# A change to a kernel

A Trainium2 kernel in raw Bass. Each change is traced through the code before it is run; then its result is given, and at the end why.

## The inputs

From the reference program:

~~~python
D_MODEL = 1024
BATCH = 1
SEQ = 512
DEPTH = 2
GRID_W = 64
CHUNK = 128
EPS = 1e-6
MIX_WIDTH = D_MODEL
RET_HEADS = 8
RET_DH = (MIX_WIDTH // 2) // RET_HEADS
RET_WIDTH = RET_HEADS * RET_DH
ROPE_BASE = 10000.0
NA_HEADS = 8
NA_DH = (MIX_WIDTH // 2) // NA_HEADS
NA_WIDTH = NA_HEADS * NA_DH
NA_WIN_R = 8
NA_WIN_C = 16
NA_QBLK = 16
AB_IN_DIM = 4 * RET_WIDTH + 3 * NA_WIDTH
SSD_INNER = 2 * D_MODEL
SSD_HEADDIM = 64
SSD_HEADS = SSD_INNER // SSD_HEADDIM
SSD_GROUPS = 4
SSD_HPG = SSD_HEADS // SSD_GROUPS
SSD_STATE = 128
SSD_CONV = 5
SSD_XBC = SSD_INNER + 2 * SSD_GROUPS * SSD_STATE
SSD_IN_DIM = SSD_INNER + SSD_XBC + 2 * SSD_HEADS
FFN_DIM = 2816
FFN_CONV = 3
N_EVEN = (DEPTH + 1) // 2
N_ODD = DEPTH // 2
CHUNK_2 = 64
N_MIXERS = 4
N_A = len(range(0, DEPTH, N_MIXERS))
N_B = len(range(1, DEPTH, N_MIXERS))
N_C = len(range(2, DEPTH, N_MIXERS))
N_D = len(range(3, DEPTH, N_MIXERS))
Q_BLOCK = 128
MLA_HEADS = 16
MLA_NOPE = 64
MLA_ROPE = 32
MLA_V = 64
def setup_inputs(seed=0):
    out = dict(first_inputs(seed))
    for name, value in second_inputs(seed + 1).items():
        if name != "x":
            out[name + "_2"] = value
    return out
def setup_inputs(seed=0):
    import zlib
    import numpy as np
    out = dict(_drawn_inputs(seed))
    spreads = {}
    factors = {'c_conv_b': 2.952,
     'norm_mix_2': 6.07,
     'norm_ffn_2': 3.682,
     'mla_q_norm_2': 8.0,
     'mla_kv_norm_2': 8.0,
     'mla_q_gain_2': 8.0,
     'mla_k_gain_2': 8.0,
     'mlstm_head_norm_2': 8.0}
    for name, (base, spread) in spreads.items():
        noise = np.random.default_rng([zlib.crc32(name.encode()), seed]).standard_normal(out[name].shape)
        drawn = base * np.exp(spread * noise) if base else spread * noise
        out[name] = __import__('jax').numpy.asarray(drawn.astype(out[name].dtype))
    for name, factor in factors.items():
        out[name] = (out[name] * factor).astype(out[name].dtype)
    return out
~~~

## The kernel

This version passes the check below. Parts that the changes do not touch are left out, as marked.

~~~python
import math
from contextlib import ExitStack
import numpy as np
import concourse.bass as bass
from concourse import mybir
F32 = mybir.dt.float32
F32R = mybir.dt.float32r
ALU = mybir.AluOpType
ACT = mybir.ActivationFunctionType
AX = mybir.AxisListType
P = 128
SEQ = 512
# ... lines 13 to 17 left out
BLOCK = 8 * P
# ... lines 19 to 42 left out
FIRST = {}
_at = 0
for _name, _n in STREAM:
    FIRST[_name] = _at
# ... lines 47 to 97 left out
class At:
    def __init__(self, base, r=None, step=4):
        self.base, self.r, self.step = base, r, step
    def __add__(self, k):
        return At(self.base + k, self.r, self.step)
    def half(self):
        return At(self.base // 2, self.r, self.step // 2)
    def quarter(self):
        return At(self.base // 4, self.r, self.step // 4)
    def value(self, mult=1, plus=0):
        b = self.base * mult + plus
        return b if self.r is None else self.r * (self.step * mult) + b
# ... lines 110 to 118 left out
def build(nc, A, stop=None):
    with ExitStack() as ctx:
        sems = {}
        def sem(name):
            if name not in sems:
                sems[name] = ctx.enter_context(nc.semaphore(name))
            return sems[name]
# ... lines 126 to 128 left out
        def place(name, n, dt=F32, at=None):
            if at is None:
                at = top[0]
                top[0] += (n + 7) // 8 * 8
            assert at + n <= words, (name, at, n, words)
            return nc.alloc_sbuf_tensor_at(name, [P, n], dt, offset=base_byte + 4 * at), at
        xT, _ = place("xT", KT * SEQ)
        wraw, w_at = place("wraw", 4 * BLOCK)
        wlo, _ = place("wlo", 4 * BLOCK, F32R, at=w_at)
        whi, _ = place("whi", 4 * BLOCK, F32R)
# ... lines 139 to 143 left out
        rstd, _ = place("rstd", SEQ)
# ... lines 145 to 150 left out
        over_hn, _ = place("over_hn", 2 * KT * SEQ, at=hn_at)
        cq_parts, _ = place("cq_parts", 6 * SEQ, F32R, at=m_at)
        over_a, _ = place("over_a", 4 * SEQ, at=a_at)
        quarter_lo, _ = place("quarter_lo", 7 * QUARTER, F32R, at=arena_at + MLP_TILES * SEQ + 4 * 2 * QUARTER)
        odd_lo, _ = place("odd_lo", QUARTER, F32R, at=sq_at + QUARTER)
        tok_hi, _ = place("tok_hi", 4 * 2 * QUARTER, F32R, at=arena_at + MLP_TILES * SEQ)
        tok_lo, _ = place("tok_lo", 4 * 2 * QUARTER, F32R, at=m_at)
# ... lines 158 to 172 left out
        def xt(m):
            return xT[:, m * SEQ:(m + 1) * SEQ]
        def mt(m):
            return mT[:, m * SEQ:(m + 1) * SEQ]
        def table_map(kind, at):
            out = {}
            for n, w in TABLES[kind]:
                out[n] = at
                at += w
# ... lines 182 to 204 left out
        def sp_load(sp, i):
            slot = i.base % 4
            sp.dma_start(wraw[:, slot * BLOCK:(slot + 1) * BLOCK],
                         A["w"][bass.ds(i.value(), 1), :, :] if i.r is not None else A["w"][i.base:i.base + 1])\
                .then_inc(sem(f"w_loaded{slot}"), 16)
# ... lines 210 to 278 left out
        def act_split(act, i):
            if i.base >= NBLOCKS:
                return
            slot = i.base % 4
            act.wait_ge(sem(f"w_loaded{slot}"), i.quarter().value(16, 16))
            act.activation(whi[:, slot * BLOCK:(slot + 1) * BLOCK], wraw[:, slot * BLOCK:(slot + 1) * BLOCK],
                           ACT.Copy).then_inc(sem("w_hi"), 1)
        def act_split_quarter(act, i, q):
            at = i % 4 * BLOCK + q * 2 * P
            act.wait_ge(sem(f"w_loaded{i % 4}"), i // 4 * 16 + 16)
            ins = act.activation(whi[:, at:at + 2 * P], wraw[:, at:at + 2 * P], ACT.Copy)
            if q == 3:
                ins.then_inc(sem("w_hi"), 1)
        def dve_split_quarter(dve, i, q):
            at = i % 4 * BLOCK + q * 2 * P
            dve.wait_ge(sem("w_hi"), i + 1)
            ins = dve.tensor_tensor(wlo[:, at:at + 2 * P], wraw[:, at:at + 2 * P], whi[:, at:at + 2 * P], ALU.subtract)
            if q == 3:
                ins.then_inc(sem("w_lo"), 1)
        def dve_split(dve, i):
            if i.base >= NBLOCKS:
                return
            slot = i.base % 4
# ... lines 302 to 310 stand in the diff
                ins.then_inc(sem("w_lo"), 1)
        def low_home(i):
            for f in range(2):
                n = i.base - FIRST[f"mlp_up{f}"] - PLAIN + 2
                if i.r is None and n in (0, 1):
                    return quarter_lo[:, 2 * n * QUARTER:(2 * n + 2) * QUARTER]
            at = i.base % 4 * BLOCK
            return wlo[:, at:at + BLOCK]
        def w_parts(i, c, n=P):
            at = (i.base % 4) * BLOCK + c
            return whi[:, at:at + n], low_home(i)[:, c:c + n]
        def three(pe, out, w, a, start, stop):
            (wh, wl), (ah, al) = w, a
# ... lines 324 to 332 left out
                  ("mix2", 0), ("ffn2", 0), ("mix2", 8), ("ffn2", 8)]
        POSTED = (1, 2, 3, 4)
        def act_rsqrt(act, src, dst, scale, eps, done, lo=0, hi=P, power=-0.5):
            act_order(act, act.activation(dst, src, ACT.Ln, bias=const(eps, lo, hi), scale=scale))
            act.activation(dst, dst, ACT.Exp, scale=power).then_inc(sem(done), 1)
        X_PIECES = (0, 2, 4)
        def act_norm(act, n):
            g, g0 = NORM_G[n]
            for m in range(KT):
                if n == 0:
                    if m == 0:
                        act.wait_ge(sem("moved0"), 32)
                    elif m in X_PIECES:
# ... lines 346 to 361 stand in the diff
                if m == 5 and n > 4:
                    act_split(act, At(FIRST[UP_OF[n]] + 2))
        def act_square(act, m):
            act.activation(mt(m), xt(m), ACT.Square).then_inc(sem("norm_sq"), 1)
        def dve_low(dve, n, m):
            g, g0 = NORM_G[n]
            dve.wait_ge(sem("norm_hi"), 8 * n + m + 1)
            dve.scalar_tensor_tensor(out=hn_parts(m)[1], in0=xt(m), scalar=col(g, g0 + m), in1=hn_parts(m)[0],
                                     op0=ALU.mult, op1=ALU.subtract).then_inc(sem("hn_ready"), 1)
        def dve_norm_sum(dve, n, lo, hi):
            for m in range(lo, hi):
                dve.wait_ge(sem("norm_sq"), 8 * n + m + 1)
                ins = dve.tensor_tensor(mt(0), mt(0), mt(m), ALU.add)
# ... lines 375 to 378 left out
        def pe_norm_sum(pe, n):
# ... lines 380 to 382 left out
            pe.matmul(bank[4][:, :], ones, mt(0), start=True, stop=True).then_inc(sem("norm_sum"), 1)
        def act_norm_rstd(act, n, power=-0.5):
            act.wait_ge(sem("norm_sum"), n + 1)
            act_rsqrt(act, bank[4][:, :], rstd[:, :], 1.0 / DM, EPS, "norm_rstd", power=power)
        def act_first_split(act, name, norm):
            if norm == 0:
                act_split(act, At(FIRST[name] + 2))
            if norm not in POSTED:
                for m in range(KT):
                    act_square(act, m)
            act_split(act, At(FIRST[name] + 3))
            act_norm_rstd(act, norm)
        def dve_first_split(dve, name, norm):
            if norm in POSTED:
                dve_norm_sum(dve, norm, 1, 3)
                dve_split(dve, At(FIRST[name] + 3))
                dve_norm_sum(dve, norm, 3, KT)
                return
            dve_split(dve, At(FIRST[name] + 2))
            dve_norm_sum(dve, norm, 1, KT)
# ... lines 403 to 414 left out
        def act_next(act, name, m):
            n = AHEAD.get(name, next_block)(m)
            if n is not None:
                act_split(act, (n if m.r is not None else At(n)) + FIRST[name])
# ... lines 419 to 422 left out
        def dve_scaled(dve, name, m, norm, out, done, scale=None, view=None, hi=P):
            wait_up(dve, name, m)
            if m.base == 0:
                dve.wait_ge(sem("norm_rstd"), norm + 1)
            src, by = bank[m.base % 4][0:hi, :], rstd[0:hi, :]
# ... lines 428 to 434 left out
        def pe_up(pe, name, norm, segments, between=None):
            b0 = FIRST[name]
            first = 3 if norm in POSTED else 2
            pe_up_first(pe, b0, norm, (0, 0, 1) if norm in POSTED else (0, 3) if norm else (0, 2))
# ... lines 439 to 441 left out
            for lo, hi, read, more in segments:
# ... lines 443 to 445 left out
                for m in tiles(pe, max(lo, first), hi):
# ... lines 447 to 450 left out
                    for k in range(KT):
                        mm = three(pe, bank[m.base % 4][:, :], w_parts(i, k * P), hn_parts(k), k == 0, k == KT - 1)
                        if m.r is None and m.base == first and k == (1 if norm in POSTED else 3):
                            pe_norm_sum(pe, norm)
# ... lines 455 to 457 left out
        def pe_up_first(pe, b0, norm, lags):
            def weights(b):
                pe.wait_ge(sem("w_lo"), b0 + b + 1 + extra(b0))
            for s in range(KT + max(lags[-1], 1)):
                for b, lag in enumerate(lags):
                    if lag:
                        continue
                    if s < KT:
                        if s == 0:
                            weights(b)
                        if b == 0:
                            pe.wait_ge(sem("norm_hi"), 8 * norm + s + 1)
                        (wh, wl), high = w_parts(At(b0 + b), s * P), hn_parts(s)[0]
                        pe.matmul(bank[b][:, :], wh, high, start=s == 0, stop=False)
                        pe.matmul(bank[b][:, :], wl, high, start=False, stop=False)
                for b, lag in enumerate(lags):
                    k = s - max(lag, 1)
                    if not 0 <= k < KT:
                        continue
                    if b == 0:
                        pe.wait_ge(sem("hn_ready"), 8 * norm + k + 1)
                    if lag:
# ... lines 480 to 486 stand in the diff
                                       stop=k == KT - 1)
                    if k == KT - 1:
                        mm.then_inc(sem("w_used"), 1)
        TOKENS = "tokens"
        def pe_tokens(pe, name, lo, read):
            for i in range(4):
                b = FIRST[name] + lo + i
                pe.wait_ge(sem("w_lo"), b + 1 + extra(FIRST[name]))
                for t in range(NT):
                    if i == 0:
                        pe.wait_ge(sem(read), lo - 3 + t)
                    for x in range(2):
                        k = 2 * i + x
                        a = [part[:, t * P:(t + 1) * P] for part in hn_parts(k)]
# ... lines 501 to 504 left out
        def pe_columns(pe, n, out):
            pe.wait_ge(sem("norm_rstd"), n + 1)
            for t in range(NT):
                mm = pe.transpose(out[:, t:t + 1], rstd[0:1, t * P:(t + 1) * P], ident[0:1, 0:1])
# ... lines 509 to 522 left out
        def act_high(act, name, k):
# ... lines 524 to 528 left out
            act.activation(ahi[:, c:c + SEQ], src(k), ACT.Copy).then_inc(sem("a_hi"), 1)
# ... lines 530 to 533 left out
        def split_at(name, K, k):
            return k.r is not None or {"c_out": 2, "ml_out": 1}.get(name, 0) <= k.base < K - 1
        def act_down(act, name, K, begun):
            b0 = FIRST[name]
            for lo, hi in ((0, 4), (4, K - 2), (K - 2, K)):
                for k in tiles(act, lo, hi):
                    if lo or k.base >= begun:
                        act_high(act, name, k)
                    if split_at(name, K, k):
                        act_split(act, k + (b0 + 2))
        def dve_down(dve, name, K, begun):
            b0 = FIRST[name]
            for lo, hi in ((0, 4), (4, K - 2), (K - 2, K)):
                for k in tiles(dve, lo, hi):
                    if lo or k.base >= begun:
                        dve_low_part(dve, name, k)
                    if name == "c_out" and (k.r is not None or k.base < K - 2):
                        dve_gained(dve, k + 2)
                    if split_at(name, K, k):
# ... lines 553 to 555 left out
        def pe_down(pe, name, K, d, free):
            b0 = FIRST[name]
            order = BANKS_FREED.get(name, (4, 5, 6, 7, 0, 1, 2, 3))
            def part(k, m):
# ... lines 560 to 562 left out
            last = K - 1 if d < 4 else K - 2
            for lo, hi in ((2, last),) if name in FIRST_ROWS else ((0, 1), (1, last)):
                for k in tiles(pe, lo, hi):
                    pe.wait_ge(sem("a_lo"), k.value(1, A0[name] + 1))
                    pe.wait_ge(sem("w_lo"), k.value(1, b0 + 1 + extra(b0)))
                    for m in order if lo == 0 else range(KT):
                        if lo == 0:
                            free(pe, m)
                        mm = part(k, m)
                    mm.then_inc(sem("w_used"), 1)
            skew = K - 1 - last
            for s in range(KT + 2 * skew):
# ... lines 575 to 578 left out
                if skew and s < KT:
                    mm = part(At(K - 2), s)
                    if s == KT - 1:
                        mm.then_inc(sem("w_used"), 1)
                if s >= 2 * skew:
                    m = s - 2 * skew
                    part(At(K - 1), m).then_inc(sem("down_done" if m < KT - 1 else "w_used"), 1)
# ... lines 586 to 608 left out
        def wait_down(eng, name, K, d, m):
            if m < KT - 1:
                eng.wait_ge(sem("down_done"), 7 * d + m + 1)
            else:
                eng.wait_ge(sem("w_used"), FIRST[name] + K + extra(FIRST[name]))
        HALF = SEQ // 2
        HALVES = (0, HALF)
        def post_squares(c):
            return bank[c // HALF][:, c:c + HALF]
        def post_sq(m):
            return over_hn[:, m * SEQ:(m + 1) * SEQ]
        def act_post(act, name, K, d):
            act_split(act, At(FIRST[name] + K + 1))
# ... lines 622 to 628 stand in the diff
        def pe_post(pe, d):
            for c in HALVES:
                pe.wait_ge(sem("post_scaled"), 2 * d + (2 if c else 1))
                for m in (KT - 2, 0, KT - 1):
                    if m == 0:
                        pe.wait_ge(sem("post_added"), d + 1)
                    else:
                        pe.wait_ge(sem("post_sq"), 8 * d + m + 1)
                    mm = pe.matmul(post_squares(c), ones, post_sq(m)[:, c:c + HALF], start=m == KT - 2, stop=m == KT - 1)
                mm.then_inc(sem("post_sum"), 1)
            pe.wait_ge(sem("post_rstd"), 2 * d + 1)
            pe_busy(pe, bank[0], 5)
# ... lines 641 to 646 stand in the diff
            dve.tensor_scalar(mt(0), bank[0][:, :], col(g, g0), None, ALU.mult).then_inc(sem("post_scaled"), 1)
            dve.wait_ge(sem("post_scaled"), 2 * d + 1)
            for m in range(1, KT - 2):
                dve.wait_ge(sem("post_sq"), 8 * d + m + 1)
                ins = dve.tensor_tensor(post_sq(0), post_sq(0), post_sq(m), ALU.add)
                if m < KT - 3:
                    dve_order(dve, ins)
# ... lines 654 to 675 stand in the diff
                                             op0=ALU.mult, op1=ALU.mult).then_inc(sem("post_unit"), 1)
                dve_low(dve, d + 1, m - 2)
# ... lines 678 to 684 stand in the diff
                if m < KT:
                    wait_down(dve, name, K, d, m)
                    dve.tensor_tensor(xt(m), xt(m), bank[m][:, :], ALU.add).then_inc(sem("x_ready"), 1)
                if m >= 1 and d < 7:
                    dve_low(dve, d + 1, m - 1)
                if m == 3:
                    dve_split(dve, At(FIRST[name] + K + 1))
        D_OF = {"ab_out": (0, 8), "down0": (1, 22), "c_out": (2, 16), "down1": (3, 22),
                "mla_o": (4, 8), "mlp_down0": (5, 32), "ml_out": (6, 8), "mlp_down1": (7, 32)}
        A0 = {}
        taken = 0
        for name_, (_, k_) in D_OF.items():
            A0[name_] = taken
# ... lines 698 to 721 left out
        def dve_ffn_up(dve, f):
            b0 = FIRST[f"up{f}"]
            for lo, hi in ((0, 4), (4, 40), (40, 44)):
                for m in tiles(dve, lo, hi):
# ... lines 726 to 738 left out
                    dve.scalar_tensor_tensor(out=c[:, 1:SEQ], in0=u[:, 0:SEQ - 1], scalar=col("fw", m + 132 * f),
                                             in1=c[:, 1:SEQ], op0=ALU.mult, op1=ALU.add).then_inc(sem("ffn_left"), 1)
                    dve.wait_ge(sem("ffn_left"), m.value(1, 44 * f + 1))
                    dve.scalar_tensor_tensor(out=c[:, 0:SEQ - 1], in0=u[:, 1:SEQ], scalar=col("fw", m + (132 * f + 88)),
                                             in1=c[:, 0:SEQ - 1], op0=ALU.mult, op1=ALU.add).then_inc(sem("ffn_conv"), 1)
# ... lines 744 to 748 left out
        def pe_ffn_up(pe, f, norm):
            pe_up(pe, f"up{f}", norm, [(2, 4, None, 0), (4, 44, "ffn_u", 44 * f - 3)])
# ... lines 751 to 794 left out
        def block_raw(f, n, q):
            i = first_pair(f) + 2 * n + (q in ("a21", "a22"))
            a = i % 4 * BLOCK + (q in ("a12", "a22")) * QUARTER
            return wraw[:, a:a + QUARTER]
        def wait_block(eng, f, n, second):
            i = first_pair(f) + 2 * n + second
            eng.wait_ge(sem(f"w_loaded{i % 4}"), i // 4 * 16 + 16)
        def quarter_hi(f, q, n):
            freed, half = {"a11": (4, 0), "s1": (4, 1), "a12": (5, 0), "s2": (5, 1), "s3": (2, 0), "s4": (2, 1),
                           "a22": (3, n % 2)}[q]
            a = (FIRST[f"mlp_up{f}"] + freed) % 4 * BLOCK + half * QUARTER
            return whi[:, a:a + QUARTER]
# ... lines 807 to 825 left out
        def pool_pairs(pool, f):
# ... lines 827 to 833 left out
            for m in range(MLP_TILES):
                pool.wait_ge(sem("mlp_hidden"), relu_done(f, m))
                pool.tensor_tensor(tile(m), tile(m), rstd[:, :], ALU.mult).then_inc(sem("sum_pool"), 1)
        def act_mlp_up(act, f):
            name, norm = f"mlp_up{f}", 5 + 2 * f
            g, g0 = NORM_G[norm]
# ... lines 840 to 842 left out
            def token_high(t):
# ... lines 844 to 847 left out
                act.activation(tok_hi[:, token(t)], mT[:, token(t)], ACT.Copy).then_inc(sem("sum_copied"), 1)
            def high(q, n):
# ... lines 850 to 859 left out
                act.activation(quarter_hi(f, q, n), src, ACT.Copy).then_inc(sem("w_hi"), 1)
            def copy_z(n):
# ... lines 862 to 866 left out
                act.activation(pair_bank(n, "z"), pair_bank(n, "x"), ACT.Copy).then_inc(sem("sum_copied"), 1)
# ... lines 868 to 879 left out
            def copy_w(n):
# ... lines 881 to 883 left out
                act.activation(w_copy(n), pair_bank(n, "w"), ACT.Copy).then_inc(sem("sum_copied"), 1)
            for m in range(PLAIN):
                if m == 0:
                    for j in range(KT):
                        act_square(act, j)
                    act_split(act, At(FIRST[name] + 3))
                    for j in range(4):
                        ins = act.activation(over_a[:, j * SEQ:(j + 1) * SEQ], xt(j), ACT.Copy, scale=col(g, g0 + j))
                    ins.then_inc(sem("sum_copied"), 1)
                    act_norm_rstd(act, norm, -1.0)
# ... lines 894 to 909 left out
            for n in range(PAIRS):
# ... lines 911 to 927 left out
                else:
                    act_split(act, At(FIRST[f"mlp_down{f}"]))
# ... lines 930 to 939 left out
            act_split(act, At(FIRST[f"mlp_down{f}"] + 1))
# ... lines 941 to 946 left out
        def dve_mlp_up(dve, f):
            name, norm = f"mlp_up{f}", 5 + 2 * f
            g, g0 = NORM_G[norm]
            def tokens(t):
# ... lines 951 to 955 left out
                if t == "t4":
                    dve.wait_ge(sem("sum_dve"), summed(f, "t2"))
                    dve.wait_ge(sem("norm_sum"), norm + 1)
                for j in range(4):
                    less = over_a[:, j * SEQ + HALF_N:(j + 1) * SEQ] if t == "t3" else mT[:, token("t1" if t == "t2" else "t2", j)]
                    ins = dve.scalar_tensor_tensor(out=mT[:, token(t, j)], in0=xt(4 + j)[:, half], scalar=col(g, g0 + 4 + j),
# ... lines 962 to 969 left out
            def block_sum(q, n):
# ... lines 971 to 979 left out
                a, b, op = {"s1": (block_raw(f, n, "a21"), block_raw(f, n, "a22"), ALU.add),
# ... lines 981 to 984 left out
            def low(q, n):
                dve.wait_ge(sem("w_hi"), split(f, q, n))
                src = sum_raw(q) if q in SUM_AT else block_raw(f, n, q)
                dve.tensor_tensor(quarter_low(q, n), src, quarter_hi(f, q, n), ALU.subtract).then_inc(sem("w_lo"), 1)
            def sum_w(n):
                dve.wait_ge(sem("w_used"), used(f, "s2", n))
                dve.wait_ge(sem("sum_copied"), w_copied(f, n))
                dve.tensor_tensor(pair_bank(n, "w"), pair_bank(n, "z"), w_copy(n), ALU.add).then_inc(sem("sum_dve"), 1)
            def sum_c(n):
                dve.wait_ge(sem("w_used"), used(f, "s3", n))
                dve.tensor_tensor(pair_tile(n, 1, 1), pair_bank(n, "z"), w_copy(n), ALU.add).then_inc(sem("sum_dve"), 1)
            for m in range(PLAIN):
                if m == 0:
                    dve_first_split(dve, name, norm)
# ... lines 999 to 1054 left out
        def pe_mlp_up(pe, f, norm):
            pe_up(pe, f"mlp_up{f}", norm, [(2, 4, None, 0), (4, PLAIN, "mlp_relu", 32 * f - 3)])
# ... lines 1057 to 1098 left out
        def dve_softplus(dve, k, y, t, stages=(0, 1, 2, 3)):
# ... lines 1100 to 1103 left out
            if 1 in stages:
                dve.wait_ge(sem("sp_exp"), k + 1)
                dve.tensor_scalar(w, u, 1.0, None, ALU.add).then_inc(sem("sp_w"), 1)
# ... lines 1107 to 1113 left out
            if 3 in stages:
                dve_order(dve, dve.tensor_tensor(l, l, c, ALU.add))
                dve.scalar_tensor_tensor(out=y, in0=y, scalar=0.0, in1=l, op0=ALU.max, op1=ALU.add)\
# ... lines 1117 to 1143 left out
        def pe_softmax(pe, n0, items, soft, turned, turn_banks, first, before, hook, begun, part=None, turn_ahead=False):
            N = len(items)
            lo, hi = part or (0, N + 3)
            def turn(n):
# ... lines 1148 to 1151 left out
                for e in range(2):
                    pe.wait_ge(sem("item_normed"), 2 * (n0 + n) + e + 1)
                    out, at = turn_at(turn_banks, n, e, w)
                    for c in range(0, w, P):
                        mm = pe.transpose(out[:, at + c:at + c + P], soft(n, e)[:, c:c + P], ident)
# ... lines 1157 to 1180 left out
        def act_softmax(act, n0, items, soft, turned, turn_banks, hook, part=None):
            N = len(items)
            lo, hi = part or (0, N + 3)
            for n in range(lo, hi):
                if 0 <= n - 2 < N:
# ... lines 1186 to 1190 left out
                    if 2 * w <= SEQ:
                        ins = act.activation(turned(m)[:, 0:2 * w], bank[turn_banks(m)[0]][:, 0:2 * w], ACT.Copy)
                    else:
                        for e in range(2):
                            ins = act.activation(turned(m)[:, e * w:e * w + w], bank[turn_banks(m)[e]][:, 0:w], ACT.Copy)
# ... lines 1196 to 1203 left out
        def dve_softmax(dve, n0, items, soft, ready, hook, part=None):
            N = len(items)
            lo, hi = part or (0, N + 1)
            for n in range(lo, hi):
                if n < N:
# ... lines 1209 to 1213 left out
                    for e in range(2):
                        dve.wait_ge(sem("item_scored"), 2 * (n0 + n) + (2 if it["shared"] else e + 1))
                        ins = dve.tensor_tensor_reduce(out=soft(n, e)[:, 0:w], in0=it["score"][e], in1=it["bias"][e],
                                                       scale=1.0, scalar=NEG, op0=ALU.add, op1=ALU.max,
# ... lines 1218 to 1324 left out
        def act_turn_values(act):
            for i in range(4):
                act.wait_ge(sem("na_banked"), i + 1)
                act.activation(vs_na[:, 2 * i * SEQ:(2 * i + 1) * SEQ], bank[6 + i % 2][:, :], ACT.Copy)\
# ... lines 1329 to 1332 left out
        def dve_rotary(dve, n, parts=(0, 1, 2)):
# ... lines 1334 to 1342 left out
            if 2 in parts:
                dve.wait_ge(sem("rot_sin"), n + 1)
                dve.tensor_tensor(x, x, t, ALU.add).then_inc(sem("rot_done"), 1)
# ... lines 1346 to 1429 left out
        def act_retention(act):
            for j in range(4):
# ... lines 1432 to 1439 left out
                act.activation(tile(RV + j), bank[2 + j % 2][:, :], ACT.Copy).then_inc(sem("ret_out"), 1)
# ... lines 1441 to 1453 left out
        def gn_dve(dve, n):
            for j, s in gn_steps(n):
                y = tile(RV + j)
                if s == 3:
                    dve.wait_ge(sem("gn_rstd"), j + 1)
                    dve.wait_ge(sem("ret_gate"), j + 1)
                    dve_order(dve, dve.tensor_tensor(y, y, rstd[:, :], ALU.mult))
                    dve.scalar_tensor_tensor(out=y, in0=y, scalar=col("gn_g", j), in1=tile(RG + j), op0=ALU.mult,
                                             op1=ALU.mult).then_inc(sem("gn_done"), 1)
        def gn_act(act, n):
            for j, s in gn_steps(n):
                if s == 0:
                    act.wait_ge(sem("gn_mean"), j + 1)
                    act.activation(tile(RV + j), bank[4][:, :], ACT.Copy).then_inc(sem("gn_centered"), 1)
                if s == 2:
# ... lines 1469 to 1471 left out
                    act_rsqrt(act, bank[4][:, :], rstd[:, :], 1.0, EPS, "gn_rstd")
# ... lines 1473 to 1502 left out
        def na_collect(act, n):
            if n % 4 == 3:
                j = n // 4
                act.wait_ge(sem("item_valued"), n + 1)
                act.activation(tile(NV + j).rearrange("p (r c) -> p c r", r=ROWS),
                               bank[6 + j % 2][:, :].rearrange("p (c r) -> p c r", r=ROWS), ACT.Copy)\
                    .then_inc(sem("na_out"), 1)
        def pool_na_tables(pool):
# ... lines 1511 to 1519 left out
            for h in range(8):
                if h in (4, 6):
                    pool.wait_ge(sem("ret_scored"), 8 * (h // 2))
                for v, shift in enumerate((16, 8, 0)):
                    a = NA_BIAS + h * RPB_READ + shift * 15
                    pool.tensor_tensor(wide(na_table(h, v), [8, SPAN], [1, ROWS]),
                                       wide(arena[:, a:a + 1], [15, SPAN], [1, ROWS]),
                                       wide(ab["namask"][:, v * 256:v * 256 + 1], [8, SPAN], [1, ROWS]), ALU.add)\
# ... lines 1528 to 1536 left out
        def pe_na(pe, part):
# ... lines 1538 to 1544 left out
            pe_softmax(pe, 0, NA_ITEMS, na_soft, na_turned, na_turn_banks, na_first, na_before, hook, 0, part, turn_ahead=True)
        def act_na(act, part):
# ... lines 1547 to 1552 left out
            act_softmax(act, 0, NA_ITEMS, na_soft, na_turned, na_turn_banks, hook, part)
        def dve_na(dve, part):
# ... lines 1555 to 1562 left out
            dve_softmax(dve, 0, NA_ITEMS, na_soft, ready, hook, part)
# ... lines 1564 to 1623 left out
        def ssd_th(j):
            return mt(6 + j % 2)
# ... lines 1626 to 1643 left out
        def act_c_up(act):
# ... lines 1645 to 1648 left out
            for lo, hi in C_SPANS:
                for m in c_tiles(act, lo, hi):
# ... lines 1651 to 1663 left out
                    if lo == 9 and m.base == 12:
                        act.wait_ge(sem("gates_turned"), 3)
                        act.activation(bias_s, bank[7][:, 0:256], ACT.Copy).then_inc(sem("gates_small"), 1)
# ... lines 1667 to 1672 left out
        def dve_c_up(dve):
            def taps(m, between=None):
                c, u = cbuf(m), ubuf(m)
                dve.wait_ge(sem("c_center"), m.value())
                for i, (tap, s) in enumerate(((1, -1), (0, -2), (3, 1), (4, 2))):
# ... lines 1678 to 1680 left out
                    dve.scalar_tensor_tensor(out=o, in0=a, scalar=col("cw", m + (24 * tap - 1)), in1=o, op0=ALU.mult,
                                             op1=ALU.add).then_inc(sem("c_conv" if i == 3 else "c_tap"), 1)
# ... lines 1683 to 1706 left out
        def dve_z(dve, j):
# ... lines 1708 to 1710 left out
            dve.tensor_tensor(ssd_z(j), bank[5][:, :], rstd[:, :], ALU.mult).then_inc(sem("ssd_z"), 1)
        def dve_dt(dve, m):
            if m == 0:
                dve.wait_ge(sem("c_read"), 1)
                dve_order(dve, dve.tensor_scalar(ssd_dt, ssd_dt, col("dtb", 0, 0, 64), None, ALU.add))
# ... lines 1716 to 1727 left out
        def act_dt(act, m):
# ... lines 1729 to 1736 left out
            if m == 7:
                act.wait_ge(sem("gates_turned"), 1)
                act.activation(la_s, bank[5][:, 0:256], ACT.Copy).then_inc(sem("gates_small"), 1)
            if m == 9:
                act.wait_ge(sem("gates_turned"), 2)
                act.activation(ssd_cs[0:32, :], bank[6][0:32, :], ACT.Copy).then_inc(sem("cs_row"), 1)
                act.activation(ssd_cs[32:64, :], bank[6][32:64, :], ACT.Copy, scale=-1.0).then_inc(sem("cs_row"), 1)
# ... lines 1744 to 1768 left out
        def pool_decays(pool):
            pool.wait_ge(sem("cs_row"), 2)
            pool.dma_start(A["cs"], ssd_cs).then_inc(sem("rows_stored"), 16)
            def raised(h):
# ... lines 1773 to 1777 left out
                for d, out in enumerate((ssd_raised(h), ssd_back(h))):
                    ins = pool.tensor_tensor(out.rearrange("p (t j) -> p t j", t=NT),
                                             ssd_row(h, d).rearrange("p (t j) -> p t j", t=NT),
                                             wide(ssd_bias(h, 0, d), [64, NT], [0, P]), ALU.add)
# ... lines 1782 to 1790 left out
            def added(j):
# ... lines 1792 to 1794 left out
                if j % 4:
                    pool.tensor_tensor(ssd_squares(1), ssd_squares(1), ssd_squares(0), ALU.add).then_inc(sem("squares_added"), 1)
# ... lines 1797 to 1877 left out
        def act_copy_x(act, g, i):
# ... lines 1879 to 1881 left out
            act.activation(ssd_x(3 - i), bank[4][:, :], ACT.Copy).then_inc(sem("ssd_x"), 1)
        def act_ssd(act):
# ... lines 1884 to 1912 left out
            for q in range(64):
                if q % 4 == 0:
                    act_split(act, At(Z0 + q // 4 + 3))
# ... lines 1916 to 1930 left out
            act_split(act, At(FIRST["c_out"] + 3))
# ... lines 1932 to 1937 left out
        def dve_ssd(dve):
            def skip(j):
                y = tile(XC + j)
                dve.wait_ge(sem("ssd_valued"), 4 * (j + 1))
                dve.scalar_tensor_tensor(out=y, in0=y, scalar=col("dskip", j), in1=bank[6 + j % 2][:, :], op0=ALU.mult,
                                         op1=ALU.add).then_inc(sem("ssd_y"), 1)
# ... lines 1944 to 2009 left out
        def mla_rq(j):
            return sq[:, 0:SEQ] if j % 2 == 0 else rstd[:, :]
# ... lines 2012 to 2021 left out
        latent_rstd = mt(6), mt(7)
# ... lines 2023 to 2026 left out
        def latent_sq(m):
            return mt(7) if m == 2 else sq[:, (m % 3 % 2) * SEQ:(m % 3 % 2 + 1) * SEQ]
# ... lines 2029 to 2060 left out
        def act_latent_high(act, i):
            a, b, _, n = RMS[i]
            for m in range(a, b):
                act.wait_ge(sem("mla_hn"), m + 1)
                act.activation(latent_parts(m)[0], tile(32 + m), ACT.Copy).then_inc(sem("mla_hi"), 1)
# ... lines 2066 to 2084 left out
        def dve_rope_key(dve, stage):
# ... lines 2086 to 2090 left out
            else:
                dve_rotate(dve, krope(), 1, "krope")
                dve.wait_ge(sem("krope"), 3)
                dve.tensor_tensor(krope(), krope(), mla_sin(1), ALU.add).then_inc(sem("krope"), 1)
# ... lines 2095 to 2118 left out
        def pe_mla_proj(pe):
# ... lines 2120 to 2129 left out
            def project(i):
# ... lines 2131 to 2138 left out
                for k in range(kt):
                    if UNITS[i][0] == "v":
                        t = UNITS[i][1] % NT * P
                        w, a = [part[:, t:t + P] for part in latent_parts(k0 + k)], w_parts(At(b), k * SEQ, SEQ)
# ... lines 2143 to 2177 left out
        def act_mla_proj(act):
# ... lines 2179 to 2182 left out
            def read(i):
# ... lines 2184 to 2186 left out
                if kind == "rope":
                    act.activation(q_rope(j), src[:, :], ACT.Copy, scale=col("qgr")).then_inc(sem("rope_read"), 1)
# ... lines 2189 to 2192 left out
                elif kind == "q":
                    act.activation(q_plain(j), src[:, :], ACT.Copy, scale=col("qgn"))
# ... lines 2195 to 2197 left out
                else:
                    a = j % NT * DM + j // NT * SEQ
                    act.activation(vs_mla[:, a:a + SEQ], src[:, :], ACT.Copy).then_inc(sem("proj_read"), 1)
# ... lines 2201 to 2205 left out
            for i in range(len(UNITS) + 2):
                if i < len(UNITS):
                    read(i)
                if i in MLA_SPLITS:
                    act_split(act, mla_split(i))
# ... lines 2211 to 2214 left out
                if i == 13:
# ... lines 2216 to 2218 left out
                    act.activation(q_minus, q_scale, ACT.Copy, scale=-1.0).then_inc(sem("q_scaled"), 1)
# ... lines 2220 to 2225 left out
        def pool_mla(pool):
            for s in range(16):
# ... lines 2228 to 2233 left out
                pool.tensor_tensor(pair_squares(s), pair_squares(s), other, ALU.add).then_inc(sem("pair_sq"), 1)
# ... lines 2235 to 2246 left out
        def dve_mla_proj(dve):
            def rope(g):
# ... lines 2249 to 2253 left out
                dve.tensor_tensor(q_turned_rope(g), q_rope(g), mla_sin(i), ALU.add).then_inc(sem("q_built"), 1)
# ... lines 2255 to 2284 left out
        def mla_collect(act, j):
            act.wait_ge(sem("item_valued"), len(NA_ITEMS) + j // 2 * 8 + 7 + j % 2)
            act.activation(over_hn[:, j * SEQ:(j + 1) * SEQ], bank[4 + j % 2][:, :], ACT.Copy).then_inc(sem("mla_out"), 1)
        def pe_mla_step(pe, s):
# ... lines 2289 to 2311 left out
            def turn(n):
# ... lines 2313 to 2320 left out
                for e in range(2):
                    pe.wait_ge(sem("item_normed"), 2 * (n0 + n) + e + 1)
                    out, at = turn_at(mla_turn_banks, n, e, w)
# ... lines 2324 to 2509 left out
        def dve_ml_weights(dve):
# ... lines 2511 to 2513 left out
            dve.tensor_tensor(w_s.rearrange("p (t g) -> p t g", t=NT), cv, gv, ALU.add).then_inc(sem("ml_w"), 1)
# ... lines 2515 to 2535 left out
        def act_ml_gates(act, m):
# ... lines 2537 to 2544 left out
            if m == 6:
                for i, dst in enumerate((g_s, f_s)):
                    act.wait_ge(sem("gates_turned"), i + 1 + 3)
                    act.activation(dst, bank[4 + i][:, 0:144], ACT.Copy).then_inc(sem("gates_small"), 1)
            if m == 7:
                act.wait_ge(sem("gates_turned"), 3 + 3)
                act.activation(ml_c, bank[6][0:NGATE, :], ACT.Copy, scale=-1.0).then_inc(sem("ml_c"), 1)
            if m == 8:
                act.wait_ge(sem("gates_turned"), 4 + 3)
                act.activation(c_s, bank[7][:, 0:144], ACT.Copy, scale=-1.0).then_inc(sem("gates_small"), 1)
        def pool_ml(pool):
# ... lines 2556 to 2573 left out
            def squares(h):
                pool.wait_ge(sem("group_sq"), 2 * h + 2 + 16)
                pool.tensor_tensor(sq[:, 0:SEQ], sq[:, 0:SEQ], sq[:, SEQ:2 * SEQ], ALU.add).then_inc(sem("squares_added"), 1)
# ... lines 2577 to 2709 left out
        def dve_ml(dve):
# ... lines 2711 to 2717 left out
            def clamp(n):
# ... lines 2719 to 2721 left out
                dve.tensor_scalar(ml_clamped(n), bc_ml[:, h * SEQ + t * P:h * SEQ + (t + 1) * P],
                                  w_s[:, t * 4 + h:t * 4 + h + 1], CAP, ALU.add, ALU.min).then_inc(sem("ml_clamped"), 1)
            def gate_read(j):
                m = At(ML_O + j)
                wait_up(dve, "ml_in", m)
                dve.tensor_tensor(tile(16 + j), bank[0][:, :], rstd[:, :], ALU.mult).then_inc(sem("ml_read"), 1)
# ... lines 2728 to 2809 left out
        def act_out(act, name):
            d, K = D_OF[name]
# ... lines 2812 to 2816 left out
        def dve_out(dve, name):
            d, K = D_OF[name]
# ... lines 2819 to 2823 left out
        def pe_out(pe, name):
            d, K = D_OF[name]
# ... lines 2826 to 2828 left out
        def _(sp):
# ... lines 2830 to 2841 left out
            for m in range(KT):
                sp.wait_ge(sem("x_ready"), 56 + m + 1)
                sp.dma_start(A["out"][m * P:(m + 1) * P, :], xt(m)).then_inc(sem("out_stored"), 16)
            sp.wait_ge(sem("out_stored"), 16 * KT)
        @block.gpsimd
        def _(pool):
# ... lines 2848 to 2856 left out
            pool.wait_ge(sem("x_ready"), 8)
# ... lines 2858 to 2863 left out
            pool.wait_ge(sem("x_ready"), 24)
# ... lines 2865 to 3049 left out
~~~

## The check

Each version is built for the chip and then run in the instruction-level simulator with its race detector on. The run must end, and the outputs must be finite and agree with the reference within bounds. A version can fail by a data race, a semaphore race, a deadlock, NaN or inf, wrong values, a read of memory that it has not written, or a refusal by the build. The simulator fills memory that was never written with NaN and refuses most reads of bytes that still belong to an earlier tile. The race detector takes semaphore waits and drains, with what follows from them, as order. Queue order serves between TensorE's matmuls and transposes, except in the row-tile case below; on another engine it does not order a compute instruction's write after an earlier compute instruction's read, whatever the distance. It also counts as data races, when nothing orders them, two engines on one PSUM bank and 32-partition quadrant, reads included; two matmuls from different row tiles of one tiling mode into one bank and quadrant; and two Pool instructions in which different Q7 cores both read or both write the same 16 partitions, the cores being counted from each operand's start partition. A wait on an engine's compute instruction covers its earlier compute instructions. Most reads of SBUF or PSUM bytes last written under another tensor's name are refused, padding included.

## Change 1, to the kernel above

~~~diff
--- before.py
+++ after.py
@@ -302,9 +302,17 @@
             dve.wait_ge(sem("w_hi"), i.value(1, 1 + extra(i.base)))
             dve.tensor_tensor(low_home(i), wraw[:, slot * BLOCK:(slot + 1) * BLOCK],
                               whi[:, slot * BLOCK:(slot + 1) * BLOCK], ALU.subtract).then_inc(sem("w_lo"), 1)
-        def dve_split_half(dve, i, part):
+        def act_split_half(act, i, part):
             at = i.base % 4 * BLOCK + part * (BLOCK // 2)
-            dve.wait_ge(sem("w_hi"), i.base + 1)
+            act.wait_ge(sem(f"w_loaded{i.base % 4}"), i.base // 4 * 16 + 16)
+            act.activation(whi[:, at:at + BLOCK // 2], wraw[:, at:at + BLOCK // 2], ACT.Copy)\
+                .then_inc(sem("w_hi" if part else "post_split"), 1)
+        def dve_split_half(dve, i, part, d):
+            at = i.base % 4 * BLOCK + part * (BLOCK // 2)
+            if part:
+                dve.wait_ge(sem("w_hi"), i.base + 1)
+            else:
+                dve.wait_ge(sem("post_split"), d + 1)
             ins = dve.tensor_tensor(wlo[:, at:at + BLOCK // 2], wraw[:, at:at + BLOCK // 2], whi[:, at:at + BLOCK // 2],
                                     ALU.subtract)
             if part:
@@ -346,16 +354,17 @@
                         act.wait_ge(sem(f"moved{X_PIECES.index(m)}"), 16)
                 else:
                     if n in POSTED and m == 0:
-                        act.wait_ge(sem("post_unit"), 10 * n - 8)
+                        act.wait_ge(sem("post_unit"), POST_UNITS * (n - 1) + 2)
                         act.activation(hn_parts(0)[0][:, 0:HALF], xt(0)[:, 0:HALF], ACT.Copy, scale=col(g, g0))
                     act.wait_ge(sem("x_ready"), 8 * (n - 1) + m + 1)
                 if n in POSTED and m == 0:
                     act.activation(hn_parts(0)[0][:, HALF:SEQ], xt(0)[:, HALF:SEQ], ACT.Copy, scale=col(g, g0))\
                         .then_inc(sem("norm_hi"), 1)
-                    act_square(act, 0)
                     continue
                 act.activation(hn_parts(m)[0], xt(m), ACT.Copy, scale=col(g, g0 + m)).then_inc(sem("norm_hi"), 1)
                 if n in POSTED:
+                    if m == 1:
+                        act_square(act, 0)
                     act_square(act, m)
                 if n == 0 and m == 1 or n > 4 and m == 2:
                     act_split(act, At(FIRST[UP_OF[n]] + 1))
@@ -480,7 +489,7 @@
                         if k == 0:
                             weights(b)
                             if norm in POSTED:
-                                pe.wait_ge(sem("post_unit"), 10 * norm - 7 + b)
+                                pe.wait_ge(sem("post_unit"), post_unit(norm - 1, b))
                         mm = three(pe, bank[b][:, :], w_parts(At(b0 + b), k * P), hn_parts(k), k == 0, k == KT - 1)
                     else:
                         mm = pe.matmul(bank[b][:, :], w_parts(At(b0 + b), k * P)[0], hn_parts(k)[1], start=False,
@@ -622,7 +631,8 @@
             for m in range(KT):
                 wait_down(act, name, K, d, m)
                 act.activation(post_sq(m), bank[m][:, :], ACT.Square).then_inc(sem("post_sq"), 1)
-            act_split(act, At(FIRST[name] + K + 2))
+            act_split_half(act, At(FIRST[name] + K + 2), 0)
+            act_split_half(act, At(FIRST[name] + K + 2), 1)
             for c in HALVES:
                 act.wait_ge(sem("post_sum"), 2 * d + (1 if c == 0 else 2))
                 act_rsqrt(act, post_squares(c), rstd[:, c:c + HALF], 1.0 / DM, EPS, "post_rstd")
@@ -641,6 +651,9 @@
         def pe_busy(pe, out, n):
             for _ in range(n):
                 pe.matmul(out[:, 0:2 * P], ones, base_t[:, 0:2 * P], start=True, stop=True)
+        POST_UNITS = 12
+        def post_unit(d, m):
+            return POST_UNITS * d + 4 + m + 1
         def dve_post(dve, name, K, d, g, g0):
             dve_split(dve, At(FIRST[name] + K + 1))
             dve.wait_ge(sem("post_sq"), 8 * d + 1)
@@ -654,22 +667,19 @@
                 else:
                     ins.then_inc(sem("post_added"), 1)
             dve.tensor_scalar(mt(1), bank[1][:, :], col(g, g0 + 1), None, ALU.mult).then_inc(sem("post_scaled"), 1)
-            dve_split_half(dve, At(FIRST[name] + K + 2), 0)
+            for part in range(2):
+                dve_split_half(dve, At(FIRST[name] + K + 2), part, d)
+            dve.wait_ge(sem("post_scaled"), 2 * d + 2)
             for i, c in enumerate(HALVES):
                 dve.wait_ge(sem("post_rstd"), 2 * d + i + 1)
-                y, x = mt(0)[:, c:c + HALF], xt(0)[:, c:c + HALF]
-                dve.tensor_tensor(y, y, rstd[:, c:c + HALF], ALU.mult).then_inc(sem("post_unit"), 1)
-                dve.wait_ge(sem("post_unit"), 10 * d + 2 * i + 1)
-                dve.tensor_tensor(x, x, y, ALU.add).then_inc(sem("x_ready" if i else "post_unit"), 1)
-                if i == 0:
-                    dve_split_half(dve, At(FIRST[name] + K + 2), 1)
-            dve.wait_ge(sem("post_scaled"), 2 * d + 2)
-            dve.tensor_tensor(mt(1), mt(1), rstd[:, :], ALU.mult).then_inc(sem("post_unit"), 1)
-            dve.wait_ge(sem("post_unit"), 10 * d + 4)
-            dve.tensor_tensor(xt(1), xt(1), mt(1), ALU.add).then_inc(sem("x_ready"), 1)
+                for m in range(2):
+                    y, x = mt(m)[:, c:c + HALF], xt(m)[:, c:c + HALF]
+                    dve.tensor_tensor(y, y, rstd[:, c:c + HALF], ALU.mult).then_inc(sem("post_unit"), 1)
+                    dve.wait_ge(sem("post_unit"), POST_UNITS * d + 3 * i + m + 1 + (m > i))
+                    dve.tensor_tensor(x, x, y, ALU.add).then_inc(sem("x_ready" if i else "post_unit"), 1)
             for m in range(2, KT + 2):
                 if m == 3:
-                    dve.wait_ge(sem("post_unit"), 10 * d + 5)
+                    dve.wait_ge(sem("post_unit"), post_unit(d, 2))
                     dve.tensor_tensor(xt(2), xt(2), mt(2), ALU.add).then_inc(sem("x_ready"), 1)
                 if m < KT:
                     dve.scalar_tensor_tensor(out=mt(m), in0=bank[m][:, :], scalar=col(g, g0 + m), in1=rstd[:, :],
@@ -678,7 +688,7 @@
         def pool_post(pool, d):
             pool.wait_ge(sem("x_ready"), 8 * d + 3)
             for m in range(3, KT):
-                pool.wait_ge(sem("post_unit"), 10 * d + m + 3)
+                pool.wait_ge(sem("post_unit"), post_unit(d, m))
                 pool.tensor_tensor(xt(m), xt(m), mt(m), ALU.add).then_inc(sem("x_ready"), 1)
         def dve_add(dve, name, K, d):
             for m in range(KT + 1):
~~~

### Trace

1. Hunks in order.
 - Hunk 1 (302): adds `act_split_half`, which copies one half block of `wraw` into `whi`. Part 0 raises new `post_split`, part 1 raises `w_hi`. `dve_split_half` takes `d` and waits on one or the other.
 - Hunk 2 (`act_norm`): the first wait becomes `POST_UNITS * (n - 1) + 2`; `act_square(act, 0)` moves from m = 0 to m = 1.
 - Hunk 3 (`pe_up_first`): the bank wait becomes `post_unit(norm - 1, b)`.
 - Hunk 4 (`act_post`): one whole split becomes two halves.
 - Hunk 5: `POST_UNITS = 12`, `post_unit(d, m) = 12d + 4 + m + 1`.
 - Hunk 6 (`dve_post`): both DVE half splits go ahead of the scaling; tiles 0 and 1 are both done by halves; the waits on `post_unit` are renumbered.
 - Hunk 7 (`pool_post`): waits `post_unit(d, m)`.

2. Hunk 1, the halves. BLOCK is 1024 words, so part 0 covers columns 0..511 of the slot and part 1 covers 512..1023. ACT raises `post_split` once per post, so `d + 1` is met by post d's part 0 for d = 0..3. Part 1 raises `w_hi` once per block, as the single split did, so `i.base + 1` still counts blocks. A wait on part 1's ACT instruction covers part 0 too. Both halves wait `w_loaded{slot}` at `i.base // 4 * 16 + 16`, the same number as `i.quarter().value(16, 16)` with no register. Widths and dtypes match the old split, and `whi` and `wraw` are SBUF. Nothing wrong here.

3. Could hunk 4 with the moved DVE splits deadlock? ACT runs both halves after its eight squares and before waiting `post_sum`. DVE issues both `post_scaled` increments and `post_added` before its splits, so PE can produce `post_sum` whatever the splits do. ACT's halves wait only on `w_loaded`; the printed lines give no path back from that to DVE's later work. The refill's own waits are left out and unchanged. No cycle appears.

4. Count `post_unit` for one post d, in DVE issue order.
 - i = 0, m = 0: multiply raises 12d+1; the add, with `"x_ready" if i else "post_unit"`, raises 12d+2.
 - i = 0, m = 1: multiply 12d+3, add 12d+4.
 - i = 1, m = 0: multiply 12d+5, add raises `x_ready` 8d+1.
 - i = 1, m = 1: multiply 12d+6, add raises `x_ready` 8d+2.
 - m = 2..7: 12d+7 to 12d+12.
 The total is 12, so `POST_UNITS` is right, and `post_unit(d, 2)` = 12d+7 and `post_unit(d, 7)` = 12d+12 name the correct products.

5. Hunk 3. With lags (0, 0, 1) only b = 2 reaches that line, asking 12d+7: `mt(2)` has then been formed from `bank[2]`, so PE may overwrite that bank. The old value, 10·norm − 7 + 2 = 10d+5, named the same product. Hunk 7 at m = 3 asks 12d+8, at m = 7 12d+12, each the product it adds. Pool's `x_ready` gate 8d+3 is raised by the tile 2 add at DVE's m = 3. These agree.

6. Hunk 2. For n = d+1, the wait 12d+2 is the add of the first half of `xt(0)`, which ACT then copies; this is exact. The second half waits `x_ready` 8d+1. Does the moved square overwrite `mt(0)` too early? It follows the m = 1 wait for `x_ready` 8d+2, which covers the earlier DVE add reading `mt(0)`. `norm_sq` still rises for square 0 and then square 1, matching `8 * n + m + 1`. Closed.

7. Hunk 6, the self-waits. Each half does `tensor_tensor(y, y, rstd…)` into `mt(m)`, then `dve.wait_ge(sem("post_unit"), POST_UNITS * d + 3 * i + m + 1 + (m > i))`, then an add reading that `y`. Put numbers in, for d = 0:
 - i = 0, m = 0: 0+0+1+0 = 1; its multiply is 1. Right.
 - i = 0, m = 1: 0+1+1+1 = 3; its multiply is 3. Right.
 - i = 1, m = 0: 3+0+1+0 = 4; its multiply is 5. Short by one.
 - i = 1, m = 1: 3+1+1+0 = 5; its multiply is 6. Short by one.
 At d = 3 the offset is 36 and the same two waits are 40 and 41 against 41 and 42.

8. Does anything else order those two pairs? The 4 is reached by the first-half add of tile 1, issued before the multiply in question. The only other wait in that pass, `post_rstd` 2d+2, stands before the multiply. For m = 1 the wait of 5 covers the previous multiply of `mt(0)`, not the one on `mt(1)[:, 256:512]`. The multiply and the add are adjacent DVE instructions with no drain between them. The Trainium skill's VectorE page says the pipeline flush after an operation does not make a same-engine read-after-write safe, and reports a following copy reading a tile's last columns stale. So the add of `mt(0)[:, 256:512]` into `xt(0)` reads bytes whose write nothing orders before it.

9. Could the short wait be a semaphore race instead? All `post_unit` increments come from DVE, in one sequence, and each waited value names one increment. No clear or second incrementer is printed. The fault is a missing order on memory.

10. The remainder of hunk 6. `post_scaled` 2d+2 is waited before the loop, covering both `mt(0)` and `mt(1)`. `post_rstd` 2d+1 covers `rstd[:, 0:256]`, and 2d+2 the rest. The tile 2 add waits 12d+7. These hold.

11. Ranking: the unordered multiply and add on `mt(0)[:, 256:512]`, met in the first post (d = 0), stands on every schedule, and the pair on `mt(1)` follows. The counts elsewhere agree and no deadlock precedes it. The forecast is a data race reported on the DVE read after its own write, before stale values could matter to the comparison.

Verdict before the run: it fails with a data race (chance of passing: 4 in 100).

### Result

The version failed with a data race.

~~~text
RaceCondition: Single-core race (core 0)
READ(mT_57) without proper synchronization with prior op WRITE(mT_57) which is DVE instruction #321, but this READ is only synchronized with DVE instructions through #320.
Prior Instruction I-6217 : DVE TensorTensor wait:S[post_rstd]>=2 out=[dt.float32@mT_57_set+256:[[4096, 128], [1, 256]]] in=[dt.float32@mT_57_set+256:[[4096, 128], [1, 256]], dt.float32@rstd_58_set+256:[[512, 128], [1, 256]]] op=AluOpType.mult  update:S[post_unit]++1
Current Instruction I-6219 : DVE TensorTensor wait:S[post_unit]>=4 out=[dt.float32@xT_49_set+256:[[4096, 128], [1, 256]]] in=[dt.float32@xT_49_set+256:[[4096, 128], [1, 256]], dt.float32@mT_57_set+256:[[4096, 128], [1, 256]]] op=AluOpType.add  update:S[x_ready]++1
~~~

## Trying a fix

Steps 7 and 8 found this fault: write #321 is the multiply on `mT` at +256, `post_unit` 5, and the add's wait of 4 covers only #320. Using `4 * i` gives 1, 3, 5 and 6, which also mends the `mt(1)` pair.

~~~diff
--- before.py
+++ after.py
@@ -676,5 +676,5 @@
                     y, x = mt(m)[:, c:c + HALF], xt(m)[:, c:c + HALF]
                     dve.tensor_tensor(y, y, rstd[:, c:c + HALF], ALU.mult).then_inc(sem("post_unit"), 1)
-                    dve.wait_ge(sem("post_unit"), POST_UNITS * d + 3 * i + m + 1 + (m > i))
+                    dve.wait_ge(sem("post_unit"), POST_UNITS * d + 4 * i + m + 1 + (m > i))
                     dve.tensor_tensor(x, x, y, ALU.add).then_inc(sem("x_ready" if i else "post_unit"), 1)
             for m in range(2, KT + 2):
~~~

Each add now waits for the increment of the multiply issued just before it, so neither second-half read is left unordered and no wait asks for a later increment. Totals stay at 12 per post, and the waits on ACT, PE and Pool keep their numbers. The remaining risk is a second fault hidden by the first, perhaps in the earlier half splits or the moved square, whose neighbours are partly left out; the printed waits give no sign of one. Chance of passing: 91 in 100.

The patched version passed the check.

The run confirms that the renumbered wait clears the race and that the check finds no second fault behind it; the patched version was not run on a chip. The patch cures the fault: each wait names the multiply just before its add, with no order beyond that. It gives up nothing of the change, since both tiles still go by halves. The half splits and the moved square were not tested alone.

## Why change 1 failed

The rule that decides the case is the check's: on DVE, an add that reads what the multiply before it wrote needs a wait that counts that multiply or a later DVE compute instruction, directly or through another engine that has waited for it, or a drain between the two. The Trainium skill's VectorE page agrees for the chip, but its measured stale reads are a per-partition scalar and a tile's tail. This add starts at the head of its half, so whether a chip returns stale data here is unclear.

Before the change the waits were exact: `10 * d + 2 * i + 1` served both halves of `mt(0)`, and `10 * d + 4` guarded `mt(1)`.

The trace in hindsight. Step 7 decided it: `3+0+1+0 = 4; its multiply is 5` holds on recount, and step 8 names the pair that the message gives. The second short wait, on the second half of `mt(1)`, is not in the message; the patched version gives it 6. Step 3 rests partly on refill waits that are left out, as it says. The pass answers in the simulator the doubts of steps 2 to 6 about the halves, the `post_unit` counts and the moved square; it leaves the chip open.

To carry over. When a change alters the number or the order of a counter's increments, list each increment and compare every wait on the counter with its own producer's count, in the last pass of a loop as well as the first.
